# A change to a kernel

A Trainium2 kernel in Tile for eight cores. Each change is traced through the code before it is run; then its result is given, and at the end why.

## The inputs

From the reference program:

~~~python
D_MODEL = 1024
BATCH = 1
SEQ = 256
DEPTH = 2
GRID_W = 64
CTX_LEN = 256
N_MIXERS = 2
EPS = 1e-6
HY_SHORT_K = 3
HY_EMB_BANDS = 16
HY_EMB_DIM = 1 + 2 * HY_EMB_BANDS
HY_FILTER_HIDDEN = 64
HY_INNER_MLPS = 2
HY_DECAY_TARGET = 1e-2
HY_FAST_DECAY_PCT = 0.3
HY_SLOW_DECAY_PCT = 1.5
MLA_HEADS = D_MODEL // 128
MLA_NOPE = 128
MLA_ROPE = 64
MLA_QK = MLA_NOPE + MLA_ROPE
MLA_V = 128
MLA_Q_LORA = 384
MLA_KV_LORA = 256
ROPE_BASE = 10000.0
Q_BLOCK = 128
SOFTMAX_SCALE = MLA_QK ** -0.5
N_EXPERTS = 16
N_GROUPS = 4
EXPERTS_PER_GROUP = N_EXPERTS // N_GROUPS
TOPK_GROUPS = 1
TOP_K = 2
D_EXPERT = 512
D_SHARED = 512
kernel_name = "hybrid_hyena_mla_grouped_moe_dit"
F32 = jnp.float32
~~~

## The kernel

This version passes the check below. Parts that the changes do not touch are left out, as marked.

~~~python
import math
import ml_dtypes
import numpy as np
import concourse.bass as bass
import concourse.tile as tile
from concourse import mybir
from concourse.kernels.custom_comms.mesh import (
    tile_mesh_allgather_device,
    tile_mesh_alltoall_device,
)
AF = mybir.ActivationFunctionType
ALU = mybir.AluOpType
AX = mybir.AxisListType
F32 = mybir.dt.float32
BF16 = mybir.dt.bfloat16
F16 = mybir.dt.float16
I32 = mybir.dt.int32
PSUM = bass.MemoryType.PSUM
ALL8 = ("core_a", "core_b", "hbm")
GROUPS = [list(range(8))]
EPS = 1e-6
OVERFLOW = True
D = 1024
L = 256
def input_shard_spec():
    return {
        "c": (None, ALL8),
        "c_ctx": (ALL8,),
        "ada_w": (None, ALL8, None),
        "exp_w1": (None, ALL8, None, None),
        "exp_w3": (None, ALL8, None, None),
        "exp_w2": (None, ALL8, None, None),
        "mla_wq_up": (None, None, ALL8),
        "mla_wkv_up": (None, None, ALL8),
    }
def _bf(a):
    return np.ascontiguousarray(a.astype(ml_dtypes.bfloat16))
def _constants():
    out = {}
    out["ident"] = _bf(np.eye(128))
    out["identh"] = np.eye(128, dtype=np.float16)
    out["identf"] = np.eye(128, dtype=np.float32)
    p = np.arange(128)
    out["jfold"] = (p[:, None] % 64 == p[None, :] % 64).astype(np.float16)
    t = np.arange(L)
    ang = 2.0 * np.pi * (t[None, :] + 0.5) * t[:, None] / (2 * L)
# ... lines 47 to 53 stand in the diff
    za = 2.0 * math.pi * bands * np.arange(L)[:, None] / L
    z = np.concatenate([tn, np.cos(za), -np.sin(za)], axis=-1)
    out["zt"] = np.ascontiguousarray(z.T.astype(np.float32))
# ... lines 57 to 66 stand in the diff
    ac = (pos % 64)[None, :] * inv[:, None]
    c64 = np.concatenate([np.cos(ar), np.cos(ar), np.cos(ac), np.cos(ac)], axis=0)
    s64 = np.concatenate([-np.sin(ar), np.sin(ar), -np.sin(ac), np.sin(ac)], axis=0)
    qt = np.concatenate([c64, s64], axis=0)
    out["ropeq"] = qt.astype(np.float32)
    kt = np.zeros((128, 8, 2, 32))
    kt[:, :, 0, :] = qt.reshape(128, 8, 32)
    kt[:64, :, 1, :] = 1.0
    out["ropek"] = np.ascontiguousarray(kt.reshape(128, 8, 64).astype(np.float32))
    out["suf"] = (p[:, None] >= p[None, :]).astype(np.float16)
    out["iota"] = np.broadcast_to(np.arange(1, 513)[None, :], (128, 512)).astype(np.float16)
    pr = np.zeros((4, 4, 3))
    order = {(i, j): r for r, (i, j) in enumerate([(0, 1), (0, 2), (0, 3), (1, 2), (1, 3), (2, 3)])}
    for g in range(4):
        for i in range(4):
            for jj, j in enumerate([q for q in range(4) if q != i]):
                pr[g, i, jj] = 24 - (6 * g + order[min(i, j), max(i, j)])
    out["prio"] = np.ascontiguousarray(np.broadcast_to(pr.reshape(1, 48), (64, 48)).astype(np.float32))
    return out
def kernel(tc, ins, outs, dump=None):
    nc = tc.nc
    if dump is None:
        dump = lambda name, ap: None
    K = {k: nc.inline_tensor(v, name="cst_" + k) for k, v in _constants().items()}
    pid = nc.partition_id()
    ctxs = []
    def pool(name, bufs, space=None):
        cm = (
            tc.tile_pool(name=name, bufs=bufs, space=space)
            if space is not None
            else tc.tile_pool(name=name, bufs=bufs)
        )
        p = cm.__enter__()
        ctxs.append(cm)
        return p
    wp = pool("weights", 1)
    wk = pool("work", 2)
    pmm = pool("pmm", 5, PSUM)
    ptr = pool("ptr", 2, PSUM)
    psm = pool("psm", 1, PSUM)
# ... lines 107 to 113 stand in the diff
        return (wp if name in PERSIST else cur[0]).tile(shape, dt, name=name, tag=tag or name)
    def mm(shape=(128, 512)):
        return pmm.tile(list(shape), F32, name="mm", tag="mm")
    def load(shape, dt, name, src, eng=None, p=None, tag=None):
# ... lines 118 to 222 stand in the diff
        tile_mesh_alltoall_device(tc, out, in_, replica_groups=GROUPS)
    silc = sb([128, 2], F16, "silc")
    nc.scalar.activation(silc[:], ccol[:], AF.Silu)
    pA = psm.tile([128, 16, 2], F32, name="pA", tag="small")
    for j in range(16):
        nc.tensor.matmul(pA[:, j, :], ada[0][:, j * 128 : (j + 1) * 128], silc[:], start=True, stop=True)
    mA = sb([128, 32], F32, "mA")
# ... lines 230 to 254 stand in the diff
        ph = mm()
        lhs = fw1f[:] if m == 0 else fw2f[:, m - 1, :]
        nc.tensor.matmul(ph[0:64, 0:L], lhs, hcur[:], start=True, stop=True)
        u = wk.tile([64, L], F32, name="fu")
# ... lines 259 to 346 stand in the diff
        for f in range(2):
# ... lines 348 to 360 stand in the diff
        nc.vector.tensor_tensor(q[:], ta[:], tb[:], op)
        PQ.append(q)
# ... lines 363 to 387 stand in the diff
    nc.vector.tensor_copy(mB[:], pB[:].rearrange("p a b -> p (a b)"))
    gB = sb([128, 8, 160], F32, "gB")
    allgather(gB[:], mB[:], "R p c -> S p R c")
    modB = sb([128, 80, 2], F32, "modB")
    nc.vector.tensor_reduce(modB[:].rearrange("p a b -> p (a b)"), gB[:].rearrange("p r c -> p c r"), AX.X, ALU.add)
    nc.vector.tensor_tensor(modB[:], modB[:], adab[:, 16:96].unsqueeze(2).to_broadcast([128, 80, 2]), ALU.add)
    def modv(layer, which):
        j = layer * 48 + which * 8 - 16
        return modB[:, j : j + 8, :]
    def gains(layer, which, gname, nm):
        t = sb([128, 8, 2], F32, nm)
        nc.vector.scalar_tensor_tensor(t[:], modv(layer, which), 1.0,
                                       col(gname, layer * 8, 8).unsqueeze(2).to_broadcast([128, 8, 2]), ALU.add, ALU.mult)
        return t
    gs_f0 = gains(0, 4, "nffn", "gs_f0")
    gs_m1 = gains(1, 1, "nmix", "gs_m1")
# ... lines 404 to 430 stand in the diff
        sq = sb([128, 8, n], BF16, "sq" + nm, tag="sqnm")
        nc.scalar.activation(sq[:], x[:].rearrange("p k b t -> p k (b t)"), AF.Square)
        pss = psm.tile([128, n], F32, name="pss", tag="small")
        for k in range(8):
            nc.tensor.matmul(pss[:], ones[:], sq[:, k, :], start=k == 0, stop=k == 7)
        xg = sb([128, 8, nb, nt], F32, "xg" + nm, tag="hnm")
        nc.vector.tensor_tensor(xg[:], x[:], bc(gs, nb, nt), ALU.mult)
        r = sb([128, n], F32, "r" + nm)
        rsqrt(r[:], pss[:], [128, n], 1.0 / D, f"n{n}")
        hb = sb([128, 8, nb, nt], F16, "hb" + nm, tag="hbnm")
        nc.vector.tensor_tensor(hb[:].rearrange("p k b t -> p k (b t)"), xg[:].rearrange("p k b t -> p k (b t)"),
                                r[:].unsqueeze(1).to_broadcast([128, 8, n]), ALU.mult)
        nc.vector.tensor_tensor(hb[:], hb[:], bc(sh, nb, nt), ALU.add)
        return hb
    def router(hb, n, nm):
        pl = psm.tile([64, 112], F32, name="pl", tag="small")
        for k in range(8):
            nc.tensor.matmul(pl[0:n, :], hb[:, k].rearrange("p b t -> p (b t)"), rwx[:, k, :], start=k == 0, stop=k == 7)
        th = sb([64, 112], F32, "rt_th" + nm)
        nc.scalar.activation(th[0:n, :], pl[0:n, :], AF.Tanh, scale=0.5)
        v = sb([64, 96], F32, "rt_v" + nm)
        nc.vector.scalar_tensor_tensor(v[0:n, :], th[0:n, 0:96], 0.5, rbx[0:n, :], ALU.mult, ALU.add)
        s = sb([64, 16], F32, "rt_s" + nm)
        nc.gpsimd.tensor_scalar(s[0:n, :], th[0:n, 96:112], 0.5, 0.5, ALU.mult, ALU.add)
        w = sb([64, 48], F32, "rt_w" + nm)
        nc.vector.tensor_tensor(w[0:n, :], v[0:n, 0:48], v[0:n, 48:96], ALU.add)
        st = sb([64, 4], F32, "rt_st" + nm)
        nc.vector.tensor_reduce(st[0:n, 0:1], w[0:n, :], AX.X, ALU.max)
        nc.vector.scalar_tensor_tensor(w[0:n, :], w[0:n, :], st[0:n, 0:1], prio[0:n, :], ALU.is_equal, ALU.mult)
        wm = sb([64, 16], F32, "rt_wm" + nm)
        nc.vector.tensor_reduce(wm[0:n, :], w[0:n, :].rearrange("p (e j) -> p e j", j=3), AX.X, ALU.max)
        nc.vector.tensor_reduce(st[0:n, 1:2], wm[0:n, :], AX.X, ALU.max)
        gs = sb([64, 16], F32, "rt_gs" + nm)
        nc.vector.scalar_tensor_tensor(gs[0:n, :], wm[0:n, :], st[0:n, 1:2], s[0:n, :], ALU.is_equal, ALU.mult,
                                       accum_out=st[0:n, 2:3])
        gb = sb([64, 16], F16, "rt_gb" + nm)
        nc.vector.reciprocal(st[0:n, 3:4], st[0:n, 2:3])
        nc.vector.tensor_scalar(gb[0:n, :], gs[0:n, :], st[0:n, 3:4], None, ALU.mult)
        return gb
    C = 128
    def moe(i, x, hb, nb, nt, nm):
        n = nb * nt
        Q = n // 16
        T = 8 * n
        ptk = ptr.tile([64, D], F16, name="tr", tag="tr")
        for k in range(8):
            nc.tensor.transpose(ptk[0:n, k * 128 : (k + 1) * 128], hb[:, k].rearrange("p b t -> p (b t)"), identh[:])
        htok = sb([n, D], F16, "htok" + nm, tag="htok")
        nc.scalar.copy(htok[:, 0:512], ptk[0:n, 0:512])
        nc.vector.tensor_copy(htok[:, 512:1024], ptk[0:n, 512:1024])
        hall = sb([128, Q, D], F16, "hall" + nm, tag="prec")
# ... lines 482 to 487 left out
        ps1, ps3 = mm(), mm()
        for p_, w_ in ((ps1, "s1"), (ps3, "s3")):
            for f in range(4):
                for k in range(8):
                    nc.tensor.matmul(p_[:, f * n : (f + 1) * n], W[i, w_][:, k, f * 128 : (f + 1) * 128], hv[:, k, :],
                                     start=k == 0, stop=k == 7)
        sa = wk.tile([128, 4 * n], F32, name="sa" + nm, tag="sa")
        nc.scalar.activation(sa[:], ps1[:, 0 : 4 * n], AF.Silu)
        nc.vector.tensor_tensor(hs[:].rearrange("p f t -> p (f t)"), sa[:], ps3[:, 0 : 4 * n], ALU.mult)
        pso = mm()
        for o in range(8):
            for f in range(4):
                nc.tensor.matmul(pso[:, o * n : (o + 1) * n], W[i, "s2"][:, f, o * 128 : (o + 1) * 128], hs[:, f, :],
                                 start=f == 0, stop=f == 3)
        xs = sb([128, 8, nb, nt], F32, "xs" + nm, tag="xs")
        nc.vector.tensor_tensor(xs[:], pso[:, 0 : 8 * n].rearrange("p (k b t) -> p k b t", k=8, b=nb),
                                bc(modv(i, 5), nb, nt), ALU.mult)
        nc.vector.tensor_tensor(xs[:], xs[:], x[:], ALU.add)
        m = sb([128, Q, 2], F16, "mk" + nm)
        nc.vector.tensor_scalar(m[:], gq[:], 0.0, None, ALU.is_gt)
        pc = psm.tile([128, Q, 2], F32, name="pc", tag="small")
        nc.tensor.matmul(pc[:].rearrange("p q e -> p (q e)"), suf[:], m[:].rearrange("p q e -> p (q e)"), start=True, stop=False)
        for q in range(Q - 1):
            nc.tensor.matmul(pc[:, q + 1 :, :], ones[:], m[:, q : q + 1, :].to_broadcast([128, Q - 1 - q, 2]),
# ... lines 512 to 514 left out
        cnt = sb([1, 1], I32, "cnt" + nm)
        nc.vector.tensor_reduce(cnt[:], pc[0:1, Q - 1, :], AX.X, ALU.max)
# ... lines 517 to 519 left out
        def chunk(j):
            io = iota[:, j * C : (j + 1) * C]
# ... lines 522 to 530 left out
            for k2 in range(4):
                px = mm()
                for k in range(2):
                    for q in range(Q):
                        nc.tensor.matmul(px[:, k * 256 : (k + 1) * 256],
                                         hall[:, q, (2 * k2 + k) * 128 : (2 * k2 + k + 1) * 128],
                                         P[:, q].rearrange("p e c -> p (e c)"), start=q == 0, stop=q == Q - 1)
                dst = xd[:, 2 * k2 : 2 * k2 + 2].rearrange("p k e c -> p (k e c)")
                (nc.scalar.copy if k2 % 2 else nc.vector.tensor_copy)(dst, px[:])
            y = []
            PgT = []
            for e in range(2):
                pa, pb = mm(), mm()
                for p_, w_ in ((pa, "w1"), (pb, "w3")):
                    for f in range(4):
                        for k in range(8):
                            nc.tensor.matmul(p_[:, f * C : (f + 1) * C], W[i, w_, e][:, k, f * 128 : (f + 1) * 128],
                                             xd[:, k, e, :], start=k == 0, stop=k == 7)
                sl = wk.tile([128, 4 * C], F32, name="sl" + nm, tag="sl")
                nc.scalar.activation(sl[:], pa[:], AF.Silu)
                he = sb([128, 4, C], F16, f"he{e}{j}" + nm, tag=f"he{e}")
                nc.vector.tensor_tensor(he[:].rearrange("p f c -> p (f c)"), sl[:], pb[:], ALU.mult)
                ye = sb([128, D], F16, f"y{e}{j}" + nm, tag=f"y{e}")
                pgt = ptr.tile([128, T], F16, name="tr", tag="tr")
                for q in range(Q):
                    nc.tensor.transpose(pgt[:, q * 128 : (q + 1) * 128], Pg[:, q, e, :], identh[:])
                gt = sb([128, T], F16, f"PgT{e}{j}" + nm, tag=f"PgT{e}")
                nc.vector.tensor_copy(gt[:], pgt[:])
                for hf in range(2):
                    py_ = mm()
                    for f in range(4):
                        nc.tensor.matmul(py_[:], he[:, f, :], W[i, "w2", e][:, f, hf * 512 : (hf + 1) * 512],
                                         start=f == 0, stop=f == 3)
                    (nc.scalar.copy if hf else nc.vector.tensor_copy)(ye[:, hf * 512 : (hf + 1) * 512], py_[:])
                y.append(ye)
                PgT.append(gt)
            qb = Q // nb
            for o in range(8):
                po = mm()
                for e in range(2):
                    nc.tensor.matmul(po[:, 0:T], y[e][:, o * 128 : (o + 1) * 128], PgT[e][:], start=e == 0, stop=e == 1)
                for b in range(nb):
                    src = po[:, b * qb * 128 : (b + 1) * qb * 128].rearrange("p (q r t) -> p r q t", q=qb, r=8)
                    dst = psend[:, :, o, b * qb * 16 : (b + 1) * qb * 16].rearrange("p r (q t) -> p r q t", q=qb)
                    g2 = modv(i, 5)[:, o, b : b + 1]
                    if j == 0:
                        if (o + b) % 2:
                            nc.scalar.activation(dst, src, AF.Copy, scale=g2)
                        else:
                            nc.vector.tensor_scalar(dst, src, g2, None, ALU.mult)
                    else:
                        tmp = wk.tile([128, 8, qb, 16], F16, name="ovf", tag="ovf")
                        nc.scalar.activation(tmp[:], src, AF.Copy, scale=g2)
                        nc.vector.tensor_tensor(dst, dst, tmp[:], ALU.add)
        chunk(0)
        if OVERFLOW:
            creg = nc.values_load(cnt[0:1, 0:1], min_val=0, max_val=T)
            with tc.If(creg > C):
                chunk(1)
                if T > 2 * C:
# ... lines 591 to 595 left out
        pr = mm()
        for r in range(8):
            nc.tensor.matmul(pr[:, 0 : 8 * n], identh[:], prec[:, r, :], start=r == 0, stop=r == 7)
        xo = sb([128, 8, nb, nt], F32, "xo" + nm)
        nc.vector.tensor_tensor(xo[:].rearrange("p k b t -> p (k b t)"), pr[:, 0 : 8 * n],
                                xs[:].rearrange("p k b t -> p (k b t)"), ALU.add)
        return xo
    po = mm()
    for o in range(8):
        for k in range(8):
            nc.tensor.matmul(po[:, o * 64 : (o + 1) * 64], outw[:, k, o * 128 : (o + 1) * 128], yall[:, k, :],
                             start=k == 0, stop=k == 7)
    x1 = sb([128, 8, 2, 32], F32, "x1")
    nc.vector.tensor_tensor(x1[:], po[:].rearrange("p (k b t) -> p k b t", k=8, b=2), bc(modv(0, 2), 2, 32), ALU.mult)
    nc.vector.tensor_tensor(x1[:], x1[:], x0r[:], ALU.add)
    dump("x1", x1)
    ecm.__exit__(None, None, None)
    lcm = tc.tile_pool(name="late", bufs=1, reuse_waits="tile")
    lp = lcm.__enter__()
    cur[0] = lp
    ropeq = load([128, L], F32, "ropeq", K["ropeq"][:, :], p=lp)
    ropek = load([128, 64], F32, "ropek", K["ropek"][:, bass.ds(pid, 1), :].rearrange("p o c -> p (o c)"), p=lp)
    jfold = load([128, 128], F16, "jfold", K["jfold"][:, :], p=lp)
    identf = load([128, 128], F32, "identf", K["identf"][:, :], p=lp)
    wqd = load([128, 8, 384], BF16, "wqd", ins["mla_wq_down"][0].rearrange("(k p) c -> p k c", p=128), p=lp)
    wkvd = load([128, 8, 320], BF16, "wkvd", ins["mla_wkv_down"][0].rearrange("(k p) c -> p k c", p=128), p=lp)
    wqu = load([128, 3, 192], BF16, "wqu", ins["mla_wq_up"][0].rearrange("(k p) c -> p k c", p=128), p=lp)
    wkvu = load([128, 2, 256], BF16, "wkvu", ins["mla_wkv_up"][0].rearrange("(k p) c -> p k c", p=128), p=lp)
    load_moe(1, lp)
    wo = load([128, 8, D], BF16, "wo", ins["mla_wo"][0].rearrange("(k p) c -> p k c", p=128), p=lp)
    hb = norm_mod(x1, 2, 32, gs_f0, modv(0, 3), "f0")
    x2 = moe(0, x1, hb, 2, 32, "m0")
    dump("x2", x2)
    hb = norm_mod(x2, 2, 32, gs_m1, modv(1, 0), "m1")
# ... lines 630 to 634 left out
    for b in range(4):
        dsl = slice(16 * b, 16 * b + 16)
        nc.gpsimd.tensor_copy(wqr[:, :, 1, dsl], wqu[:, :, 128 + 16 * swap[b] : 144 + 16 * swap[b]])
        nc.gpsimd.tensor_copy(wkr[:, :, 1, dsl], wkvd[:, :, 256 + 16 * swap[b] : 272 + 16 * swap[b]])
    SCALE = 192.0 ** -0.5
    qtab = sb([128, L], F32, "qtab")
    nc.vector.tensor_scalar(qtab[:], ropeq[:], col("qhr"), SCALE, ALU.mult, ALU.mult)
    qhn = sb([128, 1], F32, "qhn")
    nc.vector.tensor_scalar(qhn[:], col("qhn"), SCALE, None, ALU.mult)
    ktab = sb([128, 64], F32, "ktab")
    nc.vector.tensor_scalar(ktab[:], ropek[:], col("khr"), None, ALU.mult)
    pq = mm()
# ... lines 647 to 650 left out
    pkv = mm()
# ... lines 652 to 657 left out
    nc.scalar.activation(sqq[:, 0:96], pq[:, 0:96], AF.Square)
# ... lines 659 to 670 left out
        nc.vector.scalar_tensor_tensor(lat[:, m * 32 : (m + 1) * 32], pq[:, m * 32 : (m + 1) * 32], col("qng", m),
                                       rl[:, 0:32], ALU.mult, ALU.mult)
    for m in range(2):
        nc.vector.scalar_tensor_tensor(lat[:, 96 + m * 64 : 160 + m * 64], pkv[:, m * 64 : (m + 1) * 64], col("kng", m),
                                       rl[:, 32:96], ALU.mult, ALU.mult)
# ... lines 676 to 720 left out
    nc.vector.scalar_tensor_tensor(kn[:], pkn[:], col("khn"), rqk[:, 256:768], ALU.mult, ALU.mult)
# ... lines 722 to 735 left out
    for qt in range(2):
# ... lines 737 to 746 left out
        pt = ptr.tile([128, 512], F16, name="tr", tag="tr")
# ... lines 748 to 770 left out
    for hf in range(2):
        pt = mm()
# ... lines 773 to 781 left out
~~~

## The check

Each version is built for the chip and then run in the instruction-level simulator with its race detector on. The run must end, and the outputs must be finite and agree with the reference within bounds. A version can fail by a data race, a semaphore race, a deadlock, NaN or inf, wrong values, a read of memory that it has not written, or a refusal by the build. The simulator fills memory that was never written with NaN and refuses most reads of bytes that still belong to an earlier tile. Tile gives a tile its slot at its first write; tiles of one tag take their slots in the order in which the code first writes them, while other ready work may be reordered; a deadlock over slots is found when the kernel is built. The race detector takes semaphore waits and drains, with what follows from them, as order. Queue order serves between TensorE's matmuls and transposes, except in the row-tile case below; on another engine it does not order a compute instruction's write after an earlier compute instruction's read, whatever the distance. It also counts as data races, when nothing orders them, two engines on one PSUM bank and 32-partition quadrant, reads included; two matmuls from different row tiles of one tiling mode into one bank and quadrant; and two Pool instructions in which different Q7 cores both read or both write the same 16 partitions, the cores being counted from each operand's start partition. A wait on an engine's compute instruction covers its earlier compute instructions. Most reads of SBUF or PSUM bytes last written under another tensor's name are refused, padding included.

## Change 1, to the kernel above

~~~diff
--- before.py
+++ after.py
@@ -47,7 +47,7 @@
     cos, sin = np.cos(ang), np.sin(ang)
     fw = np.stack([cos, sin]).reshape(2, 2, 128, L).transpose(2, 1, 0, 3)
     out["dftf"] = np.ascontiguousarray(fw.reshape(128, 4 * L).astype(np.float16))
-    iv = (np.stack([cos.T, sin.T]) / L).reshape(2, 2, 128, L).transpose(2, 1, 0, 3)
+    iv = (np.stack([cos.T, sin.T]) * (16.0 / L)).reshape(2, 2, 128, L).transpose(2, 1, 0, 3)
     out["dfti"] = np.ascontiguousarray(iv.reshape(128, 4 * L).astype(np.float16))
     tn = np.linspace(0.0, 1.0, L)[:, None]
     bands = np.linspace(1e-4, 15, 16)[None, :]
@@ -57,10 +57,8 @@
     lo, hi = math.log(1e-2) / 1.5, math.log(1e-2) / 0.3
     deltas = np.abs(np.linspace(lo, hi, D))
     dec = np.exp(-tn * deltas[None, :])
-    dec2 = np.stack([dec, dec], axis=1)
-    dec2[0, 1, :] = 0.0
-    dec2 = dec2.reshape(2, 128, 2, 8, 128).transpose(1, 3, 0, 2, 4)
-    out["decay"] = np.ascontiguousarray(dec2.reshape(128, 8, 512).astype(np.float32))
+    dec = dec.reshape(2, 128, 8, 128).transpose(1, 2, 0, 3)
+    out["decay"] = np.ascontiguousarray(dec.reshape(128, 8, 256).astype(np.float32))
     pos = np.arange(L)
     inv = 10000.0 ** (-np.arange(0, 32, 2) / 32.0)
     ar = (pos // 64)[None, :] * inv[:, None]
@@ -107,7 +105,7 @@
     ecm = tc.tile_pool(name="early", bufs=1)
     ep = ecm.__enter__()
     cur = [ep]
-    PERSIST = {"adab", "vb", "ones", "modB", "gs_f0", "gs_m1", "gs_f1", "rwx", "rbx", "x1"}
+    PERSIST = {"adab", "vb", "ones", "modB", "gs_f0", "gs_m1", "gs_f1", "rwx", "rbx", "x1", "onesf", "mhalf"}
     EARLY = {"ada0a", "vecA", "zt", "fw1", "fw2", "fw3", "decay", "dftf", "dfti", "inw", "ada0b", "ada1", "outw", "rw",
              "rbias", "xt_x0", "xt_x1", "xt_ctx0", "xt_ctx1"}
     def sb(shape, dt, name, tag=None):
@@ -118,105 +116,73 @@
         t = (p or (ep if name in EARLY else wp)).tile(shape, dt, name=name, tag=tag or name)
         (eng or nc.sync).dma_start(t[:], src)
         return t
+    def rws(ap):
+        return ap.flatten().rearrange("(r c) -> r c", c=128)
+    my = bass.ds(pid * 128, 128)
     ccol = sb([128, 2], BF16, "ccol")
     nc.sync.dma_start(ccol[:, 0:1], ins["c"][0, :].unsqueeze(1))
-    nc.sync.dma_start(ccol[:, 1:2], ins["c_ctx"][:].unsqueeze(1))
+    nc.scalar.dma_start(ccol[:, 1:2], ins["c_ctx"][:].unsqueeze(1))
     def ada_chunk(n):
         t = ep.tile([128, 2048], BF16, name="ada", tag="ada", bufs=3)
         nc.sync.dma_start(t[:], ins["ada_w"][n // 3, :, (n % 3) * 2048 : (n % 3 + 1) * 2048])
         return t
+    warm = sb([128, 1], F32, "warm")
+    nc.vector.memset(warm[:], 0.0)
+    nc.scalar.activation(warm[:], warm[:], AF.Silu)
     ada = [ada_chunk(0)]
-    vecA = load([96, 128], BF16, "vecA", ins["ada_b"][:, :].flatten().rearrange("(r c) -> r c", c=128))
+    vec1 = ep.tile([128, 2, 128], BF16, name="vec1")
+    nc.gpsimd.memset(vec1[:, 1, :], 0.0)
+    rows = {}
+    def vrow(t, base, name, n, src, cols=128, c0=0, eng=None):
+        if c0 == 0:
+            rows[name] = (base, vrow.next)
+            vrow.next += n
+        r = rows[name][1]
+        (eng or nc.scalar).dma_start(t[r : r + n, c0 : c0 + cols], src)
+    vrow.next = 0
+    vrow(vec1[:, 0, :], 0, "adab", 96, rws(ins["ada_b"][:, :]))
+    vrow(vec1[:, 0, :], 0, "nmix", 16, rws(ins["norm_mix_g"][:, :]))
     ident = load([128, 128], BF16, "ident", K["ident"][:, :])
-    identh = load([128, 128], F16, "identh", K["identh"][:, :])
-    xt = []
-    for src in ("x", "ctx"):
-        for i in range(2):
-            xt.append(load([128, D], BF16, f"xt_{src}{i}", ins[src][0, i * 128 : (i + 1) * 128, :]))
-    vecB = sb([128, 128], BF16, "vecB")
-    nc.vector.memset(vecB[:], 0.0)
-    rows = {}
-    nrow = [0]
-    def vrow(name, n, src, cols=128, c0=0):
-        if c0 == 0:
-            rows[name] = nrow[0]
-            nrow[0] += n
-        r = rows[name]
-        nc.sync.dma_start(vecB[r : r + n, c0 : c0 + cols], src)
-    def rws(ap):
-        return ap.flatten().rearrange("(r c) -> r c", c=128)
-    my = bass.ds(pid * 128, 128)
-    vrow("nmix", 16, rws(ins["norm_mix_g"][:, :]))
-    vrow("nffn", 16, rws(ins["norm_ffn_g"][:, :]))
-    vrow("inb", 3, ins["hy_in_b"][0, :].rearrange("(j c) -> j c", j=3)[:, my])
-    for kk in range(3):
-        vrow(f"cw{kk}", 3, ins["hy_conv_w"][0, kk, :].rearrange("(j c) -> j c", j=3)[:, my])
-    vrow("cb", 3, ins["hy_conv_b"][0, :].rearrange("(j c) -> j c", j=3)[:, my])
-    vrow("fb", 1, ins["hy_f_bias"][0:1, my])
-    vrow("freq", 1, ins["hy_sin_freq"][0:1, :], cols=64)
-    vrow("b1", 1, ins["hy_f_b1"][0:1, :], cols=64)
-    vrow("b2", 2, ins["hy_f_b2"][0, :, :], cols=64)
-    vrow("outb", 8, rws(ins["hy_out_b"][:, :]))
-    vrow("qng", 3, rws(ins["mla_q_norm_g"][:, :]))
-    vrow("kng", 2, rws(ins["mla_kv_norm_g"][:, :]))
-    vrow("qhn", 1, ins["mla_q_head_g"][0:1, 0:128])
-    vrow("khn", 1, ins["mla_k_head_g"][0:1, 0:128])
-    swap = (1, 0, 3, 2)
-    for nm, key in (("qhr", "mla_q_head_g"), ("khr", "mla_k_head_g")):
-        vrow(nm, 1, ins[key][0:1, 128:192], cols=64)
-        for b in range(4):
-            s0 = 128 + 16 * swap[b]
-            vrow(nm, 1, ins[key][0:1, s0 : s0 + 16], cols=16, c0=64 + 16 * b)
-    zt = load([33, L], F32, "zt", K["zt"][:, :])
-    fw1 = load([33, 64], BF16, "fw1", ins["hy_f_w1"][0])
-    fw2 = load([64, 2, 64], BF16, "fw2", ins["hy_f_w2"][0].rearrange("m a b -> a m b"))
+    xt = ep.tile([128, 4, D], BF16, name="xt")
+    for i in range(4):
+        nc.sync.dma_start(xt[:, i, :], ins[("x", "ctx")[i // 2]][0, (i % 2) * 128 : (i % 2 + 1) * 128, :])
+    zt = load([33, L], F32, "zt", K["zt"][:, :], eng=nc.scalar)
+    fw1 = load([33, 64], BF16, "fw1", ins["hy_f_w1"][0], eng=nc.scalar)
+    vrow.next = 0
+    v1 = vec1[:, 1, :]
+    vrow(v1, 128, "freq", 1, ins["hy_sin_freq"][0:1, :], cols=64, eng=nc.scalar)
+    vrow(v1, 128, "b1", 1, ins["hy_f_b1"][0:1, :], cols=64, eng=nc.scalar)
+    vrow(v1, 128, "b2", 2, ins["hy_f_b2"][0, :, :], cols=64, eng=nc.scalar)
+    vrow(v1, 128, "inb", 3, ins["hy_in_b"][0, :].rearrange("(j c) -> j c", j=3)[:, my], eng=nc.sync)
+    vrow(v1, 128, "cw", 9, ins["hy_conv_w"][0].flatten().rearrange("(q c) -> q c", q=9)[:, my], eng=nc.sync)
+    vrow(v1, 128, "cb", 3, ins["hy_conv_b"][0, :].rearrange("(j c) -> j c", j=3)[:, my], eng=nc.sync)
+    fw2 = load([64, 2, 64], BF16, "fw2", ins["hy_f_w2"][0].rearrange("m a b -> a m b"), eng=nc.scalar)
     fw3 = load([64, 2, 128], BF16, "fw3", ins["hy_f_w3"][0].rearrange("a (m c) -> a m c", m=2)[:, :, my])
-    decay = load([128, 512], F32, "decay", K["decay"][:, bass.ds(pid, 1), :].rearrange("p o c -> p (o c)"))
-    dftf = load([128, 2, 2, L], F16, "dftf", K["dftf"][:, :].rearrange("p (k s f) -> p k s f", k=2, s=2))
+    decay = load([128, 2, 128], F32, "decay", K["decay"][:, bass.ds(pid, 1), :].rearrange("p o (t c) -> p (o t) c", t=2))
+    fbb = load([128, 128], BF16, "fbb", ins["hy_f_bias"][0:1, my].to_broadcast([128, 128]))
     inw = ep.tile([128, 8, 3, 128], BF16, name="inw")
-    for j in range(3):
+    for j in (1, 2, 0):
         nc.sync.dma_start(
             inw[:, :, j, :],
             ins["hy_in_w"][0, :, j * D : (j + 1) * D].rearrange("(k p) c -> p k c", p=128)[:, :, my],
         )
+    dftf = load([128, 2, 2, L], F16, "dftf", K["dftf"][:, :].rearrange("p (k s f) -> p k s f", k=2, s=2))
+    ada += [ada_chunk(1), ada_chunk(2)]
     dfti = load([128, 2, 2, L], F16, "dfti", K["dfti"][:, :].rearrange("p (k s f) -> p k s f", k=2, s=2))
-    ada += [ada_chunk(1), ada_chunk(2)]
-    xown = sb([64, D], BF16, "xown")
-    nc.sync.dma_start(xown[0:32, :], ins["x"][0, bass.ds(pid * 32, 32), :])
-    nc.sync.dma_start(xown[32:64, :], ins["ctx"][0, bass.ds(pid * 32, 32), :])
-    outw = load([128, 8, D], BF16, "outw", ins["hy_out_w"][0].rearrange("(k p) c -> p k c", p=128))
-    rw = load([128, 8, 16], BF16, "rw", ins["router_w"][:, :].rearrange("(k p) e -> p k e", p=128))
-    rbias = load([64, 16], BF16, "rbias", ins["router_bias"][:].unsqueeze(0).to_broadcast([64, 16]))
-    suf = load([128, 128], F16, "suf", K["suf"][:, :])
-    iota = load([128, 512], F16, "iota", K["iota"][:, :])
-    prio = load([64, 48], F32, "prio", K["prio"][:, :])
-    W = {}
-    def load_moe(i, p):
-        for e in range(2):
-            for nm in ("w1", "w3"):
-                W[i, nm, e] = load([128, 8, 512], BF16, f"{nm}_{i}_{e}",
-                                   ins["exp_" + nm][i, e].rearrange("(k p) f -> p k f", p=128), p=wp, tag=f"{nm}_{e}")
-            W[i, "w2", e] = load([128, 4, D], BF16, f"w2_{i}_{e}",
-                                 ins["exp_w2"][i, e].rearrange("(k p) f -> p k f", p=128), p=wp, tag=f"w2_{e}")
-        for nm in ("w1", "w3"):
-            W[i, "s" + nm[1]] = load([128, 8, 512], BF16, f"sh{nm}_{i}",
-                                     ins["sh_" + nm][i].rearrange("(k p) f -> p k f", p=128), p=wp, tag=f"sh{nm}")
-        W[i, "s2"] = load([128, 4, D], BF16, f"shw2_{i}", ins["sh_w2"][i].rearrange("(k p) f -> p k f", p=128), p=wp, tag="shw2")
-    load_moe(0, wp)
+    identh = load([128, 128], F16, "identh", K["identh"][:, :])
     ones = sb([128, 128], F16, "ones")
     nc.vector.memset(ones[:], 1.0)
+    onesf = sb([128, 128], F32, "onesf")
+    nc.vector.memset(onesf[:], 1.0)
+    mhalf = sb([128, 64], F32, "mhalf")
+    nc.gpsimd.memset(mhalf[:], -0.5)
     def rsqrt(dst, src, shape, scale, nm):
         x = wk.tile(shape, F32, name="rs_x" + nm)
-        y = wk.tile(shape, F32, name="rs_y" + nm)
-        t = wk.tile(shape, F32, name="rs_t" + nm)
         nc.vector.tensor_scalar(x[:], src, scale, EPS, ALU.mult, ALU.add)
-        nc.vector.tensor_scalar(t[:].bitcast(I32), x[:].bitcast(I32), 1, None, ALU.arith_shift_right)
-        nc.vector.tensor_scalar(y[:].bitcast(I32), t[:].bitcast(I32), -1.0, float(0x5F3759DF), ALU.mult, ALU.add)
-        for it in range(3):
-            last = it == 2
-            nc.vector.scalar_tensor_tensor(t[:], y[:], -0.5, x[:], ALU.mult, ALU.mult)
-            nc.vector.tensor_tensor(t[:], t[:], y[:], ALU.mult)
-            nc.vector.scalar_tensor_tensor(dst if last else y[:], t[:], 1.5, y[:], ALU.add, ALU.mult)
+        e = mhalf[0 : shape[0], 0 : min(shape[1], 64)]
+        for o in range(0, shape[1], 64):
+            w = min(64, shape[1] - o)
+            nc.gpsimd.tensor_tensor(dst[:, o : o + w], x[:, o : o + w], e[:, 0:w], ALU.pow)
     def allgather(out, in_, pat, sizes=None):
         tile_mesh_allgather_device(tc, out, in_, pat, sizes, replica_groups=GROUPS)
     def alltoall(out, in_):
@@ -230,25 +196,96 @@
     nc.vector.tensor_copy(mA[:], pA[:].rearrange("p a b -> p (a b)"))
     gA = sb([128, 8, 32], F32, "gA")
     allgather(gA[:], mA[:], "R p c -> S p R c")
-    pt = ptr.tile([128, 512], BF16, name="tr", tag="tr")
-    nc.tensor.transpose(pt[:, 0:96], vecA[:], ident[0:96, 0:96])
-    adab = sb([128, 96], F32, "adab")
-    nc.vector.tensor_copy(adab[:], pt[:, 0:96])
-    pt = ptr.tile([128, 512], BF16, name="tr", tag="tr")
-    nc.tensor.transpose(pt[:, 0:128], vecB[:], ident[:])
-    vb = sb([128, 128], F32, "vb")
-    nc.vector.tensor_copy(vb[:], pt[:, 0:128])
+    vb = sb([128, 384], F32, "vb")
+    def columns(src, base, n):
+        pt = ptr.tile([128, D], BF16, name="tr", tag="tr")
+        nc.tensor.transpose(pt[:, 0:n], src[0:n, :], ident[0:n, 0:n])
+        nc.vector.tensor_copy(vb[:, base : base + n], pt[:, 0:n])
+    columns(vec1[:, 0, :], 0, 112)
+    columns(vec1[:, 1, :], 128, 32)
+    adab = vb[:, 0:96]
     def col(name, i=0, n=1):
-        r = rows[name] + i
+        r = rows[name][0] + rows[name][1] + i
         return vb[:, r : r + n]
+    ss = sb([128, 4], F32, "ss")
+    junk = [sb([128, D], BF16, f"junk{i}") for i in range(2)]
+    xT = sb([128, 8, 512], BF16, "xT")
+    for i in range(4):
+        if i % 2 == 0:
+            nc.scalar.activation(junk[0][:], xt[:, i, :], AF.Square, accum_out=ss[:, i : i + 1])
+        else:
+            nc.vector.scalar_tensor_tensor(junk[1][:], xt[:, i, :], 1.0, xt[:, i, :], ALU.mult, ALU.mult,
+                                           accum_out=ss[:, i : i + 1])
+    for k2 in range(4):
+        pt = ptr.tile([128, D], BF16, name="tr", tag="tr")
+        for k in range(2):
+            for i in range(4):
+                nc.tensor.transpose(pt[:, k * 512 + i * 128 : k * 512 + (i + 1) * 128],
+                                    xt[:, i, (2 * k2 + k) * 128 : (2 * k2 + k + 1) * 128], ident[:])
+        dst = xT[:, 2 * k2 : 2 * k2 + 2].rearrange("p k t -> p (k t)")
+        (nc.vector.tensor_copy if k2 % 2 else nc.scalar.copy)(dst, pt[:])
+    rs = sb([128, 4], F32, "rs4")
+    rsqrt(rs[:], ss[:], [128, 4], 1.0 / D, "4")
+    diag = sb([128, 4, 128], F32, "diag")
+    for i in range(4):
+        nc.vector.tensor_scalar(diag[:, i, :], ident[:], rs[:, i : i + 1], None, ALU.mult)
+    prb = mm()
+    for i in range(4):
+        nc.tensor.matmul(prb[:, i * 128 : (i + 1) * 128], onesf[:], diag[:, i, :], start=True, stop=True)
+    rbc = sb([128, 512], F32, "rbc")
+    nc.scalar.copy(rbc[:], prb[:])
+    modA = sb([128, 16, 2], F32, "modA")
+    nc.vector.tensor_reduce(modA[:].rearrange("p a b -> p (a b)"), gA[:].rearrange("p r c -> p c r"), AX.X, ALU.add)
+    nc.vector.tensor_tensor(modA[:], modA[:], adab[:, 0:16].unsqueeze(2).to_broadcast([128, 16, 2]), ALU.add)
+    gsA = sb([128, 8, 2], F32, "gsA")
+    nc.vector.scalar_tensor_tensor(gsA[:], modA[:, 8:16, :], 1.0,
+                                   col("nmix", 0, 8).unsqueeze(2).to_broadcast([128, 8, 2]), ALU.add, ALU.mult)
+    shA = sb([128, 8, 2], F16, "shA")
+    nc.gpsimd.tensor_copy(shA[:], modA[:, 0:8, :])
+    dump("modA", modA)
+    hT = sb([128, 8, 512], F16, "hT")
+    for k in range(8):
+        for b in range(2):
+            sl = slice(b * 256, (b + 1) * 256)
+            if (2 * k + b) % 3 == 2:
+                nc.scalar.activation(hT[:, k, sl], xT[:, k, sl], AF.Copy, scale=gsA[:, k, b : b + 1])
+            else:
+                nc.vector.tensor_scalar(hT[:, k, sl], xT[:, k, sl], gsA[:, k, b : b + 1], None, ALU.mult)
+    dump("hT", hT)
+    z = []
+    for j in (1, 2, 0):
+        pu = mm()
+        for k in range(8):
+            nc.tensor.matmul(pu[:], inw[:, k, j, :], hT[:, k, :], start=k == 0, stop=k == 7)
+        pcs = psm.tile([128, 2], F32, name="pcs", tag="small")
+        for k in range(8):
+            nc.tensor.matmul(pcs[:], inw[:, k, j, :], shA[:, k, :], start=k == 0, stop=k == 7)
+        cst = sb([128, 2], F32, f"cst{j}")
+        nc.vector.tensor_scalar(cst[:], pcs[:], col("inb", j), None, ALU.add)
+        ur = ep.tile([128, 512], F32, name="ur", tag="ur")
+        nc.vector.tensor_tensor(ur[:], pu[:], rbc[:], ALU.mult)
+        up = ep.tile([128, 2, 258], F32, name="up", tag="up", bufs=2)
+        nc.gpsimd.memset(up[:, :, 0:1], 0.0)
+        nc.gpsimd.memset(up[:, :, 257:258], 0.0)
+        for b in range(2):
+            nc.scalar.activation(up[:, b, 1:257], ur[:, b * 256 : (b + 1) * 256], AF.Identity, bias=cst[:, b : b + 1])
+        zz = sb([128, 2, 256], F32, f"z{j}")
+        nc.vector.tensor_scalar(zz[:], up[:, :, 1:257], col("cw", 3 + j), col("cb", j), ALU.mult, ALU.add)
+        nc.vector.scalar_tensor_tensor(zz[:], up[:, :, 0:256], col("cw", j), zz[:], ALU.mult, ALU.add)
+        nc.vector.scalar_tensor_tensor(zz[:], up[:, :, 2:258], col("cw", 6 + j), zz[:], ALU.mult, ALU.add)
+        z.append(zz)
+    z1, zv, z0 = z
+    vg = sb([128, 2, 256], F16, "vg")
+    nc.vector.tensor_tensor(vg[:], z1[:], zv[:], ALU.mult)
+    dump("vg", vg)
     fw1f = sb([33, 64], F32, "fw1f")
-    nc.vector.tensor_copy(fw1f[:], fw1[:])
+    nc.gpsimd.tensor_copy(fw1f[:], fw1[:])
     fw2f = sb([64, 2, 64], F32, "fw2f")
-    nc.vector.tensor_copy(fw2f[:], fw2[:])
+    nc.gpsimd.tensor_copy(fw2f[:], fw2[:])
     frq = sb([64, 4], F32, "frq")
-    nc.vector.tensor_scalar(frq[:, 0:1], col("freq")[0:64], 1.0 / (2 * math.pi), None, ALU.mult)
+    nc.gpsimd.tensor_scalar(frq[:, 0:1], col("freq")[0:64], 1.0 / (2 * math.pi), None, ALU.mult)
     for m, nm in enumerate((("b1", 0), ("b2", 0), ("b2", 1))):
-        nc.vector.tensor_tensor(frq[:, m + 1 : m + 2], col(*nm)[0:64], frq[:, 0:1], ALU.mult)
+        nc.gpsimd.tensor_tensor(frq[:, m + 1 : m + 2], col(*nm)[0:64], frq[:, 0:1], ALU.mult)
     MAGIC = 12582912.0
     hcur = zt
     for m in range(3):
@@ -259,88 +296,44 @@
         r = wk.tile([64, L], F32, name="fr")
         nc.vector.tensor_scalar(u[:], ph[0:64, 0:L], frq[:, 0:1], frq[:, m + 1 : m + 2], ALU.mult, ALU.add)
         nc.vector.tensor_scalar(r[:], u[:], MAGIC, MAGIC, ALU.add, ALU.subtract)
-        nc.vector.tensor_tensor(u[:], u[:], r[:], ALU.subtract)
+        nc.gpsimd.tensor_tensor(u[:], u[:], r[:], ALU.subtract)
         hcur = wk.tile([64, L], F32 if m < 2 else F16, name=f"fh{m}")
         nc.scalar.activation(hcur[:], u[:], AF.Sin, scale=6.283185)
     pf = mm()
     for t in range(2):
         nc.tensor.matmul(pf[:, t * 256 : (t + 1) * 256], hcur[:, t * 128 : (t + 1) * 128],
                          fw3[:].rearrange("p m c -> p (m c)"), start=True, stop=True)
-    hd_ = sb([128, 2, 2, 128], F32, "hdec", tag="tb")
-    nc.vector.tensor_tensor(hd_[:].rearrange("p a b c -> p (a b c)"), pf[:], decay[:], ALU.mult)
+    hd_ = sb([128, 2, 2, 128], F32, "hdec")
+    nc.vector.tensor_tensor(hd_[:], pf[:].rearrange("p (t m c) -> p t m c", t=2, m=2),
+                            decay[:].unsqueeze(2).to_broadcast([128, 2, 2, 128]), ALU.mult)
+    nc.vector.memset(hd_[0:1, 0, 1, :], 0.0)
     habs = sb([128, 4, 128], F16, "habs")
     nc.scalar.activation(habs[:].rearrange("p a c -> p (a c)"), hd_[:].rearrange("p a b c -> p (a b c)"), AF.Abs)
-    pn = psm.tile([128, 1], F32, name="pn", tag="small")
+    pn = psm.tile([128, 128], F32, name="pn", tag="small")
     for q in range(4):
-        nc.tensor.matmul(pn[:], habs[:, q, :], ones[:, 0:1], start=q == 0, stop=q == 3)
-    fnorm = sb([128, 4], F32, "fnorm")
-    nc.vector.tensor_copy(fnorm[:, 0:1], pn[:])
-    nc.vector.reciprocal(fnorm[:, 1:2], fnorm[:, 0:1])
-    nc.vector.tensor_tensor(fnorm[:, 2:3], fnorm[:, 0:1], col("fb"), ALU.mult)
+        nc.tensor.matmul(pn[:], ones[:], habs[:, q, :], start=q == 0, stop=q == 3)
+    rn = sb([128, 128], F32, "rn")
+    nc.vector.reciprocal(rn[:], pn[:])
     hsd = sb([128, 2, 2, 128], F16, "hsd")
-    nc.vector.tensor_tensor(hsd[:, :, 0, :], hd_[:, :, 0, :], hd_[:, :, 1, :], ALU.add)
-    nc.vector.tensor_tensor(hsd[:, :, 1, :], hd_[:, :, 0, :], hd_[:, :, 1, :], ALU.subtract)
+    nc.gpsimd.tensor_tensor(hsd[:, :, 0, :], hd_[:, :, 0, :], hd_[:, :, 1, :], ALU.add)
+    nc.gpsimd.tensor_tensor(hsd[:, :, 1, :], hd_[:, :, 0, :], hd_[:, :, 1, :], ALU.subtract)
     pk = mm()
     for s in range(2):
         for f in range(2):
             o = pk[:, (s * 2 + f) * 128 : (s * 2 + f + 1) * 128]
             for t in range(2):
                 nc.tensor.matmul(o, dftf[:, t, s, f * 128 : (f + 1) * 128], hsd[:, t, s, :], start=t == 0, stop=t == 1)
-    kf = sb([128, 2, 2, 128], F32, "kf")
-    nc.vector.tensor_copy(kf[:].rearrange("p a b c -> p (a b c)"), pk[:])
-    ss = sb([128, 4], F32, "ss")
-    xn = [sb([128, D], F16, f"xn{i}") for i in range(4)]
-    for i in range(4):
-        nc.scalar.activation(xn[i][:], xt[i][:], AF.Square, accum_out=ss[:, i : i + 1])
-    rs = sb([128, 4], F32, "rs4")
-    rsqrt(rs[:], ss[:], [128, 4], 1.0 / D, "4")
-    for i in range(4):
-        nc.vector.tensor_scalar(xn[i][:], xt[i][:], rs[:, i : i + 1], None, ALU.mult)
-    xT = sb([128, 8, 512], F16, "xT")
-    for k in range(8):
-        pt = ptr.tile([128, 512], F16, name="tr", tag="tr")
-        for i in range(4):
-            nc.tensor.transpose(pt[:, i * 128 : (i + 1) * 128], xn[i][:, k * 128 : (k + 1) * 128], identh[:])
-        nc.scalar.copy(xT[:, k, :], pt[:])
-    modA = sb([128, 16, 2], F32, "modA")
-    nc.vector.tensor_reduce(modA[:].rearrange("p a b -> p (a b)"), gA[:].rearrange("p r c -> p c r"), AX.X, ALU.add)
-    nc.vector.tensor_tensor(modA[:], modA[:], adab[:, 0:16].unsqueeze(2).to_broadcast([128, 16, 2]), ALU.add)
-    gsA = sb([128, 8, 2], F32, "gsA")
-    nc.vector.scalar_tensor_tensor(gsA[:], modA[:, 8:16, :], 1.0,
-                                   col("nmix", 0, 8).unsqueeze(2).to_broadcast([128, 8, 2]), ALU.add, ALU.mult)
-    dump("modA", modA)
-    hT = xT
-    for k in range(8):
-        for b in range(2):
-            sl = slice(b * 256, (b + 1) * 256)
-            nc.vector.tensor_scalar(hT[:, k, sl], xT[:, k, sl], gsA[:, k, b : b + 1], modA[:, k, b : b + 1],
-                                    ALU.mult, ALU.add)
-    dump("hT", hT)
-    z = []
-    for j in (1, 2, 0):
-        pu = mm()
-        for k in range(8):
-            nc.tensor.matmul(pu[:], inw[:, k, j, :], hT[:, k, :], start=k == 0, stop=k == 7)
-        up = ep.tile([128, 2, 258], F32, name="up", tag="up", bufs=2)
-        nc.gpsimd.memset(up[:, :, 0:1], 0.0)
-        nc.gpsimd.memset(up[:, :, 257:258], 0.0)
-        nc.scalar.activation(up[:, :, 1:257], pu[:].rearrange("p (b t) -> p b t", b=2), AF.Identity, bias=col("inb", j))
-        zz = sb([128, 2, 256], F32, f"z{j}")
-        nc.vector.tensor_scalar(zz[:], up[:, :, 1:257], col("cw1", j), col("cb", j), ALU.mult, ALU.add)
-        nc.vector.scalar_tensor_tensor(zz[:], up[:, :, 0:256], col("cw0", j), zz[:], ALU.mult, ALU.add)
-        nc.vector.scalar_tensor_tensor(zz[:], up[:, :, 2:258], col("cw2", j), zz[:], ALU.mult, ALU.add)
-        z.append(zz)
-    z1, zv, z0 = z
-    vg = sb([128, 2, 256], F16, "vg")
-    nc.vector.tensor_tensor(vg[:], z1[:], zv[:], ALU.mult)
-    dump("vg", vg)
-    pt = ptr.tile([128, 512], F16, name="tr", tag="tr")
+    kf = sb([128, 2, 2, 128], F16, "kf")
+    nc.vector.tensor_tensor(kf[:].rearrange("p a b c -> p (a b) c"), pk[:].rearrange("p (q c) -> p q c", q=4),
+                            rn[:].unsqueeze(1).to_broadcast([128, 4, 128]), ALU.mult)
+    nc.gpsimd.tensor_tensor(kf[:, 0], kf[:, 0], fbb[:].unsqueeze(1).to_broadcast([128, 2, 128]), ALU.add)
+    pt = ptr.tile([128, D], F16, name="tr", tag="tr")
     for t in range(2):
         for b in range(2):
             q = t * 2 + b
             nc.tensor.transpose(pt[:, q * 128 : (q + 1) * 128], vg[:, b, t * 128 : (t + 1) * 128], identh[:])
     vgT = sb([128, 2, 2, 128], F16, "vgT")
-    nc.scalar.copy(vgT[:].rearrange("p a b c -> p (a b c)"), pt[:])
+    nc.scalar.copy(vgT[:].rearrange("p a b c -> p (a b c)"), pt[:, 0:512])
     V = []
     for s in range(2):
         pv = mm()
@@ -348,13 +341,15 @@
             for t in range(2):
                 nc.tensor.matmul(pv[:, f * 256 : (f + 1) * 256], dftf[:, t, s, f * 128 : (f + 1) * 128],
                                  vgT[:, t].rearrange("p b c -> p (b c)"), start=t == 0, stop=t == 1)
-        V.append(pv[:].rearrange("p (f b c) -> p f b c", f=2, b=2))
+        vs = sb([128, 2, 2, 128], F16, f"vs{s}")
+        nc.scalar.mul(vs[:].rearrange("p f b c -> p (f b c)"), pv[:], 1.0 / 16)
+        V.append(vs[:])
     kre = kf[:, 0].unsqueeze(2).to_broadcast([128, 2, 2, 128])
     kim = kf[:, 1].unsqueeze(2).to_broadcast([128, 2, 2, 128])
     PQ = []
     for a0, a1, op, nm in ((kre, kim, ALU.subtract, "P"), (kim, kre, ALU.add, "Q")):
-        ta = ep.tile([128, 2, 2, 128], F32, name="ta", tag="ta")
-        tb = ep.tile([128, 2, 2, 128], F32, name="tb", tag="tb")
+        ta = ep.tile([128, 2, 2, 128], F16, name="ta", tag="ta", bufs=2)
+        tb = ep.tile([128, 2, 2, 128], F16, name="tb", tag="tb", bufs=2)
         nc.vector.tensor_tensor(ta[:], V[0], a0, ALU.mult)
         nc.vector.tensor_tensor(tb[:], V[1], a1, ALU.mult)
         q = sb([128, 2, 2, 128], F16, "spec" + nm)
@@ -363,25 +358,70 @@
     py = mm()
     for b in range(2):
         n = 0
-        for f in range(2):
-            for s in range(2):
+        for s in range(2):
+            for f in range(2):
                 nc.tensor.matmul(py[:, b * 256 : (b + 1) * 256], PQ[s][:, f, b, :], dfti[:, f, s, :],
                                  start=n == 0, stop=n == 3)
                 n += 1
-    ya = sb([128, 512], F32, "ya", tag="ta")
-    nc.vector.scalar_tensor_tensor(ya[:], vg[:].rearrange("p b t -> p (b t)"), fnorm[:, 2:3], py[:], ALU.mult, ALU.add)
     ysend = sb([128, 8, 64], F16, "ysend")
-    nc.vector.scalar_tensor_tensor(ysend[:].rearrange("p s (b t) -> p b s t", b=2)[:, 0], ya[:, 0:256].rearrange("p (s t) -> p s t", s=8),
-                                   fnorm[:, 1:2], z0[:, 0].rearrange("p (s t) -> p s t", s=8), ALU.mult, ALU.mult)
-    nc.vector.scalar_tensor_tensor(ysend[:].rearrange("p s (b t) -> p b s t", b=2)[:, 1], ya[:, 256:512].rearrange("p (s t) -> p s t", s=8),
-                                   fnorm[:, 1:2], z0[:, 1].rearrange("p (s t) -> p s t", s=8), ALU.mult, ALU.mult)
+    nc.vector.tensor_tensor(ysend[:].rearrange("p s (b t) -> p b s t", b=2), py[:].rearrange("p (b s t) -> p b s t", b=2, s=8),
+                            z0[:].rearrange("p b (s t) -> p b s t", s=8), ALU.mult)
     dump("ysend", ysend)
     yall = sb([128, 8, 64], F16, "yall")
     alltoall(yall[:], ysend[:])
+    xown = sb([64, D], BF16, "xown")
+    nc.sync.dma_start(xown[0:32, :], ins["x"][0, bass.ds(pid * 32, 32), :])
+    nc.sync.dma_start(xown[32:64, :], ins["ctx"][0, bass.ds(pid * 32, 32), :])
+    ada += [ada_chunk(3), ada_chunk(4), ada_chunk(5)]
+    outw = ep.tile([128, 8, D], BF16, name="outw")
+    for q in range(4):
+        nc.sync.dma_start(outw[:, :, q * 256 : (q + 1) * 256],
+                          ins["hy_out_w"][0][:, q * 256 : (q + 1) * 256].rearrange("(k p) c -> p k c", p=128))
+    rw = load([128, 8, 16], BF16, "rw", ins["router_w"][:, :].rearrange("(k p) e -> p k e", p=128))
+    rbias = load([64, 16], BF16, "rbias", ins["router_bias"][:].unsqueeze(0).to_broadcast([64, 16]))
+    vec2 = ep.tile([128, 128], BF16, name="vec2")
+    nc.gpsimd.memset(vec2[:], 0.0)
+    vrow.next = 0
+    vrow(vec2, 256, "nffn", 16, rws(ins["norm_ffn_g"][:, :]), eng=nc.sync)
+    vrow(vec2, 256, "outb", 8, rws(ins["hy_out_b"][:, :]), eng=nc.sync)
+    vrow(vec2, 256, "qng", 3, rws(ins["mla_q_norm_g"][:, :]), eng=nc.sync)
+    vrow(vec2, 256, "kng", 2, rws(ins["mla_kv_norm_g"][:, :]), eng=nc.sync)
+    vrow(vec2, 256, "qhn", 1, ins["mla_q_head_g"][0:1, 0:128], eng=nc.sync)
+    vrow(vec2, 256, "khn", 1, ins["mla_k_head_g"][0:1, 0:128], eng=nc.sync)
+    swap = (1, 0, 3, 2)
+    for nm, key in (("qhr", "mla_q_head_g"), ("khr", "mla_k_head_g")):
+        vrow(vec2, 256, nm, 1, ins[key][0:1, 128:192], cols=64, eng=nc.sync)
+        for c0 in range(2):
+            src = ins[key][0, 128:192].rearrange("(a h c) -> a h c", a=2, h=2)[:, 1 - c0, :].unsqueeze(0)
+            r = rows[nm][1]
+            dst = vec2[r : r + 1, 64:128].rearrange("p (a h c) -> p a h c", a=2, h=2)[:, :, c0, :]
+            nc.sync.dma_start(dst, src)
+    suf = load([128, 128], F16, "suf", K["suf"][:, :])
+    iota = load([128, 512], F16, "iota", K["iota"][:, :])
+    prio = load([64, 48], F32, "prio", K["prio"][:, :])
+    W = {}
+    def load_moe(i, p):
+        for e in range(2):
+            for nm in ("w1", "w3", "w2"):
+                rows_ = 4 if nm == "w2" else 8
+                t = wp.tile([128, rows_, D if nm == "w2" else 512], BF16, name=f"{nm}_{i}_{e}", tag=f"{nm}_{e}")
+                W[i, nm, e] = t
+                src = ins["exp_" + nm][i, e].rearrange("(k p) f -> p k f", p=128)
+                for h in range(2):
+                    sl = slice(h * rows_ // 2, (h + 1) * rows_ // 2)
+                    nc.sync.dma_start(t[:, sl, :], src[:, sl, :])
+        for nm in ("w1", "w3", "w2"):
+            rows_ = 4 if nm == "w2" else 8
+            t = wp.tile([128, rows_, D if nm == "w2" else 512], BF16, name=f"sh{nm}_{i}", tag=f"sh{nm}")
+            W[i, "s" + nm[1]] = t
+            src = ins["sh_" + nm][i].rearrange("(k p) f -> p k f", p=128)
+            for h in range(2):
+                sl = slice(h * rows_ // 2, (h + 1) * rows_ // 2)
+                nc.sync.dma_start(t[:, sl, :], src[:, sl, :])
+    load_moe(0, wp)
+    columns(vec2, 256, 64)
     pB = psm.tile([128, 80, 2], F32, name="pB", tag="small")
     for j in range(80):
-        if j % 16 == 0 and j >= 32:
-            ada.append(ada_chunk(j // 16 + 1))
         src = ada[j // 16 + 1][:, (j % 16) * 128 : (j % 16 + 1) * 128]
         nc.tensor.matmul(pB[:, j, :], src, silc[:], start=True, stop=True)
     mB = sb([128, 160], F32, "mB")
@@ -404,27 +444,29 @@
     gs_f1 = gains(1, 4, "nffn", "gs_f1")
     def bc(v, nb, nt):
         return v[:, :, 0:nb].unsqueeze(3).to_broadcast([128, 8, nb, nt])
-    pt = ptr.tile([128, 512], BF16, name="tr", tag="tr")
+    pt = ptr.tile([128, D], BF16, name="tr", tag="tr")
     for k in range(8):
         nc.tensor.transpose(pt[:, k * 64 : (k + 1) * 64], xown[:, k * 128 : (k + 1) * 128], ident[0:64, 0:64])
     x0r = sb([128, 8, 2, 32], F32, "x0r")
     gob = sb([128, 8, 2], F32, "gob")
     nc.vector.tensor_tensor(gob[:], modv(0, 2), col("outb", 0, 8).unsqueeze(2).to_broadcast([128, 8, 2]), ALU.mult)
-    nc.vector.tensor_tensor(x0r[:], pt[:].rearrange("p (k b t) -> p k b t", k=8, b=2), bc(gob, 2, 32), ALU.add)
+    nc.vector.tensor_tensor(x0r[:], pt[:, 0:512].rearrange("p (k b t) -> p k b t", k=8, b=2), bc(gob, 2, 32), ALU.add)
     rwx = sb([128, 8, 112], BF16, "rwx")
     rbx = sb([64, 96], F32, "rbx")
     rbr = sb([64, 16], F32, "rbr")
     nc.gpsimd.tensor_scalar(rbr[:], rbias[:], 0.5, None, ALU.add)
-    for g in range(4):
-        for ii in range(4):
-            e0 = 4 * g + ii
-            oth = [4 * g + jj for jj in range(4) if jj != ii]
-            c0 = 3 * e0
-            nc.gpsimd.tensor_copy(rwx[:, :, c0 : c0 + 3], rw[:, :, e0 : e0 + 1].to_broadcast([128, 8, 3]))
-            nc.gpsimd.tensor_copy(rbx[:, c0 : c0 + 3], rbr[:, e0 : e0 + 1].to_broadcast([64, 3]))
-            for jj in range(3):
-                nc.gpsimd.tensor_copy(rwx[:, :, 48 + c0 + jj], rw[:, :, oth[jj]])
-                nc.gpsimd.tensor_copy(rbx[:, 48 + c0 + jj : 49 + c0 + jj], rbr[:, oth[jj] : oth[jj] + 1])
+    nc.gpsimd.tensor_copy(rwx[:, :, 0:48].rearrange("p k (e j) -> p k e j", j=3), rw[:].unsqueeze(3).to_broadcast([128, 8, 16, 3]))
+    nc.gpsimd.tensor_copy(rbx[:, 0:48].rearrange("p (e j) -> p e j", j=3), rbr[:].unsqueeze(2).to_broadcast([64, 16, 3]))
+    rw4 = rw[:].rearrange("p k (g j) -> p k g j", g=4)
+    rb4 = rbr[:].rearrange("p (g j) -> p g j", g=4)
+    rwo = rwx[:, :, 48:96].rearrange("p k (g i j) -> p k g i j", g=4, i=4)
+    rbo = rbx[:, 48:96].rearrange("p (g i j) -> p g i j", g=4, i=4)
+    for ii in range(4):
+        for lo, hi in ((0, ii), (ii + 1, 4)):
+            if hi > lo:
+                d0 = lo if lo < ii else lo - 1
+                nc.gpsimd.tensor_copy(rwo[:, :, :, ii, d0 : d0 + hi - lo], rw4[:, :, :, lo:hi])
+                nc.gpsimd.tensor_copy(rbo[:, :, ii, d0 : d0 + hi - lo], rb4[:, :, lo:hi])
     nc.gpsimd.tensor_copy(rwx[:, :, 96:112], rw[:])
     def norm_mod(x, nb, nt, gs, sh, nm):
         n = nb * nt
~~~

### Trace

1. The diff, in order.
 - `dfti` is scaled by 16; `decay` loses its doubled axis and becomes 256 wide.
 - `onesf` and `mhalf` join the persistent names.
 - Vectors move to `vec1`/`vec2`, read out into `vb[128,384]` by `columns`.
 - `xt` becomes one tile; loads are reordered over queues.
 - `rsqrt` becomes a GpSimd `ALU.pow`.
 - Normalisation moves behind the input matmul (`diag`, `prb`, `rbc`, `shA`, `pcs`, `cst`, `ur`).
 - The filter norm and bias move into `kf` (`rn`, `fbb`); `vs0`/`vs1` hold the spectra as fp16.
 - Late loads move after `alltoall`; `ada` chunks 3 to 5 are issued together.
 - `rwx`/`rbx` are built with fewer Pool copies; `tr` tiles widen to 1024 two-byte columns.

2. Vector rows. First half: `adab` takes 96 rows and `nmix` 16, together 112; `columns(vec1[:, 0, :], 0, 112)` reads exactly those. Second half: 1+1+2+3+9+3 = 19 rows, with 32 read; `nc.gpsimd.memset(vec1[:, 1, :], 0.0)` fills the other 13. `vec2`: 16+8+3+2+1+1+1+1 = 33 rows, 64 read, also zeroed first. Bases 0, 128 and 256 do not overlap in `vb`. `col("cw", 3 + j)` selects tap 1, because the flattened index is 3·tap + j. For `qhr`, block (a, 0) takes (a, 1) and the reverse, which is the old swap (1,0,3,2). Every byte read has a writer under its own name.

3. `rsqrt`. DVE writes x = src·scale + EPS, and Pool raises it to `mhalf`, -0.5. For width 4 there is one trip with w=4; for 64, one; for 768 there would be twelve, the last at o=704. Is x ever nonpositive? It is a mean square plus 1e-6, so no. Can Pool meet PSUM? The source is read by DVE and x lies in SBUF. Do Q7 cores collide? In the printed calls all three operands start at partition 0, so each core keeps to its own 16 partitions. Some later calls are left out. The Trainium skill does not list `pow` for GpSimd; a small build risk stays.

4. PSUM. A `tr` tile of 1024 two-byte elements is 2048 bytes, one bank; 5+2+1 gives 8 banks. Each k2 trip writes eight 128-wide transposes, the last at columns 896 to 1023, and the copy reads all 1024. Do successive `start=True` groups in `prb` harm each other? Each is one closed matmul on its own columns, and the PSUM page of the Trainium skill says `first_mm` clears bits, not data. Finished columns survive.

5. Normalisation. `diag[p,i,t]` = δ(p,t)·rs[p,i], and ones times it puts rs of token i·128+t on every partition. Then u = (Wᵀ(x·g))·r + Wᵀ·shift + b: `ur`, `pcs`, `cst` and the Identity bias form that sum. `ss` columns 0 and 2 come from ACT and 1 and 3 from DVE, all four before `rsqrt`. The `small` slot passes from pA through pcs three times, pn and pB, each read by one DVE instruction before the next begins. No cycle arises there.

6. Filter. `pf` columns are t·256 + m·128 + c, which the 4-D view and the broadcast over m match. The old table's zero at time 0, m=1 becomes `memset(hd_[0:1, 0, 1, :], 0.0)`, placed before `habs` and `hsd`. `pn` with a ones stationary gives the norm of channel c along the free axis, which is how `rn` is used. Is adding the bias to `kf[:, 0]` right? Index 0 is s=0, cosine; a unit impulse at time 0 has cosine spectrum 1 and sine spectrum 0, so it adds fb·v. The 1/16 in `vs` cancels the 16 in `dfti`. P and Q take operands as before, and `py` only swaps the order of its four terms. Values stay well inside fp16.

7. `ada` has three slots. Could the code stop at chunk 4, which needs chunk 1 released by pB j=0..15, while `columns(vec2, ...)` needs DMAs written after it on sync? Those DMAs do not depend on chunk 4, and ready work may pass a tile that has no slot. The pB matmuls j=0..15 need only chunk 1, `silc` and pB's slot. Chunk 4 then loads, chunk 5 after j=31. The chain has no loop.

8. Router. rwx column 48 + 12g + 3i + d: for i=1, source 0 goes to d=0 and sources 2,3 to d=1,2; i=3 takes 0..2 in one copy. Columns 0..47 repeat each expert three times and 96..111 are copied last. This matches the old loops.

9. Space. Early grows by hT 8 KiB, junk 4, diag, rbc, ur, hdec and vs 2 each, and shrinks by xn 8, decay 1 and kf 1: about 13 KiB up. Persistent tiles grow under 2 KiB. `rsqrt` drops two work tiles per call, each double-buffered; that could return part of this amount. The lines that would fix the total are left out, so refusal for space remains possible but is not shown.

10. Remaining operands. `fbb` is a DRAM row broadcast to 128 partitions; a DMA source may repeat. `ysend` reads one PSUM operand and one SBUF operand. The `decay` view merges a size-one axis. All close.

11. The riskiest new access is the in-place Pool add of `fbb` into `kf[:, 0]` after DVE's write; both are accesses of the tile `kf`, so Tile orders them, and the spectral products that read `kre` follow. Ahead of it in risk stand two unprinted matters, the space total and Pool `pow`. The printed lines show no fault, so a pass is forecast.

Verdict before the run: it passes the check (chance of passing: 70 in 100).

### Result

The version was refused by the build.

~~~text
ValueError: Not enough space for pool "early" with 115.59375 kb per partition, max_allocated=0 in MemoryType.SB. There was 106.65625 kb per partition left
Pool allocated at kernel.py:106
~~~

## Trying a fix

Step 9 left the total open; the printed early tiles settle it. With each rounded up to 32 bytes and `bufs` counted, they sum to 118368 bytes, the message's 115.59375 kb. The space left is 106.65625 kb, so 8.9375 kb is missing. The change set this off: the old `hT = xT` became a second 8 KiB tile, and `hdec`, which shared the tag `tb`, got 2 KiB of its own beside new tiles such as `diag`, also 2 KiB. A repair has to free 8.9375 kb without tying up a live tile. Making `xT` fp16 lets the gains be applied in place again, for 8 KiB. `diag` is last read by the `prb` matmuls, before `hdec` appears in the code, and has its size, so one tag frees 2 KiB.

~~~diff
--- before.py
+++ after.py
@@ -210,5 +210,5 @@
     ss = sb([128, 4], F32, "ss")
     junk = [sb([128, D], BF16, f"junk{i}") for i in range(2)]
-    xT = sb([128, 8, 512], BF16, "xT")
+    xT = sb([128, 8, 512], F16, "xT")
     for i in range(4):
         if i % 2 == 0:
@@ -244,5 +244,5 @@
     nc.gpsimd.tensor_copy(shA[:], modA[:, 0:8, :])
     dump("modA", modA)
-    hT = sb([128, 8, 512], F16, "hT")
+    hT = xT
     for k in range(8):
         for b in range(2):
@@ -304,5 +304,5 @@
         nc.tensor.matmul(pf[:, t * 256 : (t + 1) * 256], hcur[:, t * 128 : (t + 1) * 128],
                          fw3[:].rearrange("p m c -> p (m c)"), start=True, stop=True)
-    hd_ = sb([128, 2, 2, 128], F32, "hdec")
+    hd_ = sb([128, 2, 2, 128], F32, "hdec", tag="diag")
     nc.vector.tensor_tensor(hd_[:], pf[:].rearrange("p (t m c) -> p t m c", t=2, m=2),
                             decay[:].unsqueeze(2).to_broadcast([128, 2, 2, 128]), ALU.mult)
~~~

The early pool falls by 10 KiB to 105.59375 kb, about 1.06 kb under the limit. The in-place gains read and write the same elements, and fp16 holds inputs of ordinary size at least as finely as bf16. `hdec` waits only for the `prb` matmuls, which need nothing from the filter, so no cycle arises, and it is written whole before it is read. The unprinted late pool and Pool `pow` remain the main risks. Chance of passing: 74 in 100.

The patched version passed the check.

The pass confirms the space total: 10 KiB is freed and 1.0625 KiB is left over. Neither sharing would do alone: each frees less than the missing 8.9375 kb. The patched version was not run on a chip. The patch cures the fault. It gives up the bf16 `xT` and the separate `hT`, and `hdec` now waits for the last read of `diag`. The late pool, which is printed in part and not wholly unprinted, and Pool `pow` raised no objection.

## Why change 1 failed

`ecm = tc.tile_pool(name="early", bufs=1)` gives each tag one slot, or as many as its tiles ask for with `bufs`, sized to its largest tile, and all of them count at once, whether or not the tiles live at the same time. That rule comes from the code and the tile language; the limit comes from the message. Before the change, the in-place `hT = xT` and the tag `tb` on `hdec` kept the pool smaller.

On a chip. The build refuses this version, so no program exists and nothing reaches a chip.

The trace in hindsight. Step 9 went wrong. Its estimate "about 13 KiB up" is sound: the printed tiles give 12.875 KiB, the two `vs` tiles counted at 2 KiB together. It then set the total aside because "the lines that would fix the total are left out", and assumed that dropped `rsqrt` tiles might pay for part of the growth.

The printed lines suffice. The printed `weights` tiles come to 81.625 KiB: 72 of expert and shared weights, 9.625 of the rest. The printed `work` tiles, two buffers each, come to about 16.6 KiB. With the `early` tiles they make about 213.8 KiB, against the roughly 208 KiB the Trainium skill's SBUF page calls usable, so left-out tiles could only worsen it. Step 9 named refusal for space as possible but ranked it below a pass. Step 11 repeated the error: it called the space total an unprinted matter and said that the printed lines show no fault, while their sum already shows it. Its worry over Pool `pow` was not borne out by the patched version, which keeps it and passes.

To carry over. When a change replaces an in-place tile or a shared tag with separate tiles in a pool of one buffer, add up the whole pool and the pools open beside it. Where the printed tiles alone pass the usable SBUF, unprinted ones cannot bring the sum back.
